# A change to a kernel

A Trainium2 kernel in raw Bass. Each change is traced through the code before it is run; then its result is given, and at the end why.

## The inputs

From the reference program:

~~~python
D_MODEL = 1024
BATCH = 1
SEQ = 512
DEPTH = 1
DEC_BATCH = 8
DEC_SEQ = 1
PAST_LEN = 2048
PAGE_SIZE = 128
MLA_HEADS = 16
Q_LORA = 384
KV_LORA = 256
NOPE_DIM = 64
ROPE_DIM = 32
V_DIM = 64
ROPE_THETA = 10000.0
Q_BLOCK = 128
SM_SCALE = 1.0 / math.sqrt(NOPE_DIM + ROPE_DIM)
SSM_EXPAND = 2
D_INNER = SSM_EXPAND * D_MODEL
SSM_HEAD_DIM = 64
SSM_HEADS = D_INNER // SSM_HEAD_DIM
SSM_GROUPS = 8
HEADS_PER_GROUP = SSM_HEADS // SSM_GROUPS
D_STATE = 128
CONV_W = 4
CONV_DIM = D_INNER + 2 * SSM_GROUPS * D_STATE
SSD_CHUNK = 128
D_FF = 4 * D_MODEL
EPS = 1e-6
IN_SPLITS = (Q_LORA, KV_LORA, ROPE_DIM, D_INNER, CONV_DIM, SSM_HEADS, D_MODEL, D_MODEL)
D_IN_PROJ = sum(IN_SPLITS)
kernel_name = "hybrid_mla_ssd_gated_decode_step"
~~~

The reference program's inputs, by name, type and shape:

~~~text
x_prompt: float32 [1, 512, 1024]
x_sample: float32 [8, 1, 1024]
cache_kv_latent: float32 [1, 160, 128, 256]
cache_k_rope: float32 [1, 160, 128, 32]
state_ssm: float32 [1, 8, 32, 64, 128]
state_conv: float32 [1, 8, 3, 4096]
page_table: int32 [8, 16]
w_in: float32 [1, 1024, 8896]
g_pre_mix: float32 [1, 1024]
g_q: float32 [1, 384]
w_uq: float32 [1, 384, 16, 96]
g_kv: float32 [1, 256]
w_uk: float32 [1, 256, 16, 64]
w_uv: float32 [1, 256, 16, 64]
w_conv: float32 [1, 4, 4096]
b_conv: float32 [1, 4096]
dt_bias: float32 [1, 32]
a_log: float32 [1, 32]
d_skip: float32 [1, 32]
g_ssm: float32 [1, 2048]
w_br_attn: float32 [1, 1024, 1024]
w_br_ssm: float32 [1, 2048, 1024]
w_out: float32 [1, 1024, 1024]
g_post_mix: float32 [1, 1024]
g_pre_mlp: float32 [1, 1024]
w_up: float32 [1, 1024, 4096]
w_down: float32 [1, 4096, 1024]
g_post_mlp: float32 [1, 1024]
~~~

## The kernel

This version passes the check below. Parts that the changes do not touch are left out, as marked.

~~~python
import numpy as np
import concourse.bass as bass
from concourse import mybir
from contextlib import ExitStack
F32 = mybir.dt.float32
F32R = mybir.dt.float32r
I32 = mybir.dt.int32
ALU = mybir.AluOpType
ACT = mybir.ActivationFunctionType
AX = mybir.AxisListType
P = 128
D_MODEL, SEQ, NB = 1024, 512, 8
T = SEQ + NB
# ... lines 14 to 23 left out
CHUNK = 128
NCH = SEQ // CHUNK
KT = D_MODEL // P
TOKT = 65
# ... lines 28 to 49 left out
LIN_N = LIN_F + KT
LIN_G = LIN_N + 2
LIN_H = LIN_G + 8 * 12
CH_C = len(PRE_CH)
CH_D = CH_C + len(FIRST_CH) + 7 * len(STEADY_CH) + len(LAST_CH)
CH_OV = CH_D + 2 * NB
CH_E = CH_OV + 2
CH_F = CH_E + KT
CH_G = CH_F + KT
N_CHUNKS = CH_G + 8 * 8
# ... lines 60 to 63 left out
        self.index, self.slot, self.turn = index, slot, turn
    def next(self):
        return Place(self.index + 1, 1 - self.slot, self.turn + self.slot)
def fixed(n):
    return Place(n, n % 2, n // 2)
def looped(base, per, i, k):
    return Place(i * per + (base + k), (base + k) % 2, i * (per // 2) + (base + k) // 2)
def c_place(base, first, steady, last, i, name):
    if isinstance(i, int) and i == 0:
        return fixed(base + first.index(name))
    start = base + len(first)
    if isinstance(i, int) and i == GROUPS:
        return fixed(start + 7 * len(steady) + last.index(name))
# ... lines 77 to 84 left out
    def link(self, ins):
        self.local += 1
        ins.then_inc(self.sem, 1)
        self.eng.wait_ge(self.sem, self.i * self.per + (self.base + self.local))
# ... lines 89 to 97 left out
SEMAPHORES = """w_loaded0 w_loaded1 w_split w_used w_hi_done dve_chain act_chain lin_done lin_free
    x_in consts_in ones_set pe_gate sp_gate act_gate exp_alog sq_x stat_done rstd_diag norm_val norm_hi act_ready
    dt_raw kpe_ready lat_sq sp_ln cs_ready rows_tr rows_ready kv_val kv_out kpe_out arena_free
    hist_in conv_out raw_act conv_acc conv_tanh xc_ready qbd_hi_s q_ready k_act v_act
    sdm_ready sdec_mm st_in0 st_in1 st_new st_out0 st_out1 scores max_bias exp_done prob_ready
    pt_done pt_ready pv_done o_ready csm_ready a_row a_seg a_exp b_ready y_done state_ready state_out
# ... lines 104 to 110 stand in the diff
                    ("gpostmlp", 8), ("dskip", 16), ("dtbias", 1), ("alog", 1), ("conv", 8 * 4 * 5)):
        SMALL[name] = (at, n)
        at += n
    return at
N_SMALL = _lay_small()
def build_layer(nc, d, o):
    ctx = ExitStack()
    with ctx:
# ... lines 119 to 122 left out
        w_stage = sb("w_stage", [P, 2, 1024])
        w_hi = sb("w_hi", [P, 2, 1024], F32R)
        w_lo = sb("w_lo", [P, 2, 1024], F32R)
# ... lines 126 to 167 left out
        def part(n, pat=None, **kw):
            v = arena[:, at[0]:at[0] + n]
            at[0] += n
            assert at[0] <= ARENA, at[0]
            return v.rearrange(pat, **kw) if pat else v
        x_sb = part(KT * T, "p (k t) -> p k t", k=KT)
        sq = part(KT * T, "p (k t) -> p k t", k=KT)
        lat = part(5 * T, "p (k t) -> p k t", k=5)
        dtw = part(5 * T, "p (k t) -> p k t", k=5)
        at[0] = 0
        raw = part(4 * RAWW, "p (k t) -> p k t", k=4)
        Kt = part(2 * T, "p (h t) -> p h t", h=2)
        xc = part(4 * CONVW, "p (k t) -> p k t", k=4)
        cacc_flat = part(2 * CONVW)
        cacc = cacc_flat.rearrange("p (k t) -> p k t", k=2)
        sC = cacc_flat[:, 0:NB * STATE].rearrange("p (b n) -> p b n", b=NB)
        sz = part(2 * T, "p (k t) -> p k t", k=2)
        yT = part(2 * T, "p (k t) -> p k t", k=2)
        state = part(256)
        sT = arena[:, at[0]:at[0] + 1024].rearrange("p (b n) -> p b n", b=NB)
        sqg = arena[:, at[0]:at[0] + 2 * T].rearrange("p (k t) -> p k t", k=2)
        seg = part(512, "p (h l) -> p h l", h=HPG)
        ecs = part(512, "p (h l) -> p h l", h=HPG)
        rtmp = arena[:, at[0]:at[0] + T]
        Mt = part(512, "p (h l) -> p h l", h=HPG)
        Cx = part(512, "p (h l) -> p h l", h=HPG)
        xdt = part(256)
        xdte = part(256)
        Brow = part(128)
        V = part(512, "p (c v) -> p c v", c=NCH)
        Pq = part(1024, "p (u s) -> p u s", u=2)
        PT = part(512)
        sS = part(2048, "p (t b n) -> p t b n", t=2, b=NB)
        Qt = part(2 * T, "p (h t) -> p h t", h=2)
        at[0] = 0
        kT0 = part(PAGES * 256, "p (j c) -> p j c", j=PAGES)
        kT1 = o_attn[:, :, :].rearrange("p k t -> p (k t)").rearrange("p (j c) -> p j c", j=PAGES)
        kr = part(PAGES * 256, "p (j c) -> p j c", j=PAGES)
        ropek = part(PAGES * PAGE, "p (j t) -> p j t", j=PAGES)
        Pexp = part(PAST + 4)
        PTs = part(256, "p (j h) -> p j h", j=PAGES)
        sga = part(KT * T, "p (k t) -> p k t", k=KT)
        tg = diag_flat
        ol_sb = diag_flat[0:16, 0:256]
        at[0] = 0
        x2 = part(KT * T, "p (k t) -> p k t", k=KT)
        etmp = arena[:, at[0]:at[0] + 2 * T].rearrange("p (k t) -> p k t", k=2)
# ... lines 215 to 220 stand in the diff
            a, _ = SMALL[name]
            return small[:, bass.ds(k + a, 1)] if not isinstance(k, int) else small[:, a + k:a + k + 1]
        def lin_cols(pl, lo=0, hi=P):
# ... lines 224 to 226 left out
        def at_g(ap3, g):
            if isinstance(g, int):
                return ap3[:, g, :]
            return ap3[:, bass.ds(g, 1), :].rearrange("p a b -> p (a b)")
# ... lines 231 to 236 left out
        S = {n: sem(n) for n in SEMAPHORES}
        block = ctx.enter_context(nc.Block())
        @block.sync
        def _(sp):
            def load_chunk(n, slot):
                sp.dma_start(w_stage[:, slot, :],
                             d["wall"][bass.ds(n, 1), :, :].rearrange("a p c -> p (a c)") if not isinstance(n, int)
                             else d["wall"][n, :, :]).then_inc(S[f"w_loaded{slot}"], 16)
            def next_chunk(n, slot):
                sp.wait_ge(S["w_split"], n - 1)
                load_chunk(n, slot)
            def stream(first, last):
                pairs = (last - first) // 2
                with sp.Fori(0, pairs) as i:
                    for j in range(2):
                        next_chunk(i * 2 + (first + j), (first + j) % 2)
                if (last - first) % 2:
                    next_chunk(last - 1, (last - 1) % 2)
            for k in range(4):
                sp.dma_start(x_sb[:, 2 * k:2 * k + 2, :], d["xT"][:, 2 * k:2 * k + 2, :]).then_inc(S["x_in"], 16)
# ... lines 257 to 281 left out
            with sp.Fori(1, NB // 2) as i:
# ... lines 283 to 289 left out
            sp.wait_ge(S["lin_free"], LIN_OV)
            for k in range(4):
                sp.dma_start(x2[:, 2 * k:2 * k + 2, :], d["xT"][:, 2 * k:2 * k + 2, :]).then_inc(S["x_again"], 16)
            stream(CH_F, N_CHUNKS)
            for k in range(KT):
                sp.wait_ge(S["y_val"], k + 1)
                sp.dma_start(o["yT"][:, k, :], mix[:, k, :]).then_inc(S["y_out"], 16)
# ... lines 297 to 307 stand in the diff
                if not isinstance(pl.index, int) or pl.index >= 2:
                    pe.wait_ge(S["lin_free"], pl.index - 1)
# ... lines 310 to 316 stand in the diff
                n = len(offs)
                first = True
# ... lines 319 to 324 stand in the diff
                                           r[:, hf * HALF:(hf + 1) * HALF],
                                           start=(k == 0 and p == 0), stop=(k == n - 1 and p == 2))
                            if first and opens:
                                open_chunk(ch, mm)
                            first = False
                mm.then_inc(S["lin_done"], 1)
            def act_rhs(n=KT):
                return [(act_hi[:, k, :], act_lo[:, k, :]) for k in range(n)]
            def mid_rhs(a, n):
                return [(mid_hi[:, k, :], mid_lo[:, k, :]) for k in range(a, a + n)]
            def statistics(out, src, n):
                for c in range(8):
                    for k in range(n):
                        mm = pe.matmul(out[:, c:c + 1], src[:, k, TOKT * c:TOKT * (c + 1)], ones[:, 0:1],
                                       start=(k == 0), stop=(k == n - 1))
                return mm
            def broadcast_stat(pl):
                free_slot(pl)
                for hf in range(2):
                    mm = pe.matmul(lin[:, pl.slot, hf, 0:HALF], ones[0:TOKT, :], diag[0:TOKT, 4 * hf:4 * hf + 4, :],
                                   start=True, stop=True)
                mm.then_inc(S["lin_done"], 1)
# ... lines 347 to 359 stand in the diff
            statistics(Pb[0:TOKT, 0, 0:8], sq[:, 3:5, :], 2).then_inc(S["stat_done"], 1)
            pe.wait_ge(S["rstd_diag"], 2)
            broadcast_stat(fixed(7))
# ... lines 363 to 365 left out
            for c in range(NCH):
                pe.transpose(Pb[:, 3, 32 * c:32 * c + 32], cs3[:, CHUNK * c:CHUNK * (c + 1)], ident[0:32, 0:32])
            for c in range(NCH):
                tr = pe.transpose(Pb[:, 3, 128 + 32 * c:160 + 32 * c], dtw[0:32, 0, CHUNK * c:CHUNK * (c + 1)],
                                  ident[0:32, 0:32])
            tr.then_inc(S["rows_tr"], 1)
            def group(i):
# ... lines 373 to 375 left out
                def project(name, between=None):
                    if has_in:
                        linear(c_lin(i, name), c_chunk(i, name), K8, act_rhs(), between=between)
# ... lines 379 to 382 left out
                def scores(u):
# ... lines 384 to 386 left out
                    pe.matmul(Pb[:, pb, 0:(q + 1) * P], Qt[0:96, h, q * P:(q + 1) * P], Kt[0:96, h, 0:(q + 1) * P],
                              start=True, stop=False)
                    pe.matmul(Pb[:, pb, q * P:(q + 1) * P], ident[:, :], amask[:, :],
                              start=False, stop=True).then_inc(S["scores"], 1)
                def transposes(u):
                    q, pb = u % 4, u % 2
                    pe.wait_ge(S["prob_ready"], g * 8 + (u + 1))
                    for j in range(q + 1):
                        tr = pe.transpose(Pb[:, 2, j * P:(j + 1) * P], Pq[:, pb, j * P:(j + 1) * P], ident[:, :])
                    tr.then_inc(S["pt_done"], 1)
                def values(u):
                    h, q, pb = u // 4, u % 4, u % 2
                    pe.wait_ge(S["pt_ready"], g * 8 + (u + 1))
                    for j in range(q + 1):
                        mm = pe.matmul(Pb[64 * h:64 * h + 64, pb, 0:P], V[:, j, 64 * h:64 * h + 64],
# ... lines 402 to 413 left out
                def scan_back(c):
# ... lines 415 to 417 left out
                    for h in range(HPG):
                        out = Pb[64 * (h % 2):64 * (h % 2) + 64, 3, P * (h // 2):P * (h // 2) + P]
# ... lines 420 to 422 left out
                    pe.matmul(Pb[:, 3, 256:512], Brow[:, :], xdte[:, :], start=True, stop=True
                              ).then_inc(S["y_done"], 1)
                pe.wait_ge(S["act_ready"], KT + 5)
                for h in range(2):
                    linear(c_lin(i, f"uq{h}"), c_chunk(i, "UQ"), [k * 256 + h * P for k in range(3)], mid_rhs(0, 3),
                           opens=(h == 0))
                ch = c_chunk(i, "UKV")
# ... lines 430 to 444 left out
                pe.wait_ge(S["lin_free"], c_lin(i, "uq1").index + 1)
# ... lines 446 to 465 left out
                pe.wait_ge(S["lin_free"], c_lin(i, "uv").index + 1)
# ... lines 467 to 489 left out
                statistics(Pb[0:TOKT, 2, 0:8], sqg, 2).then_inc(S["g_stat"], 1)
# ... lines 491 to 502 left out
            def row(i, odd):
# ... lines 504 to 515 left out
                for n in range(4):
                    for k in range(2):
                        pe.matmul(Pb[0:16, n, :], qlb[:, k, :], (kT0, kT1)[odd][:, 4 * n:4 * n + 4, k * P:(k + 1) * P],
                                  start=(k == 0), stop=False)
                    mm = pe.matmul(Pb[0:16, n, :], qpb[lo:lo + 32, :], ropek[lo:lo + 32, 4 * n:4 * n + 4, :],
                                   start=False, stop=True)
                mm.then_inc(S["sc_done"], 1)
                for j, name in enumerate(("ga", "gb")):
                    linear(pl_of(name), looped(CH_D, 4, i, 2 * odd + j), K8, act_rhs())
# ... lines 525 to 534 left out
                pe.wait_ge(S["lin_free"], pl_of("PT").index + 1)
# ... lines 536 to 544 left out
                pe.wait_ge(S["lin_free"], pl_of("OL").index + 1)
# ... lines 546 to 550 left out
            with pe.Fori(0, NB // 2) as i:
# ... lines 552 to 556 left out
            for pr in range(8):
                ch = fixed(CH_OV + pr // 4)
                if pr % 4 == 0:
                    pe.wait_ge(S["w_split"], ch.index + 1)
                for k in range(2):
# ... lines 562 to 564 left out
                    for n, (w, r) in enumerate(((w_hi, view[0]), (w_hi, view[1]), (w_lo, view[0]))):
                        mm = pe.matmul(lin[:, pl.slot, 0, 16 * pr:16 * pr + 16], w[:, ch.slot, off:off + P], r,
                                       start=(k == 0 and n == 0), stop=(k == 1 and n == 2))
                        if pr % 4 == 0 and k == 0 and n == 0:
                            open_chunk(ch, mm)
# ... lines 570 to 572 left out
            with pe.Fori(0, KT // 2) as i:
                for j in range(2):
                    linear(looped(LIN_E, 2, i, j), looped(CH_E, 2, i, j), K8, mid_rhs(0, KT))
            pe.wait_ge(S["mg_ready"], KT)
# ... lines 577 to 600 stand in the diff
                    up(lambda k: looped(la, 24, i, k), lambda k: looped(ca, 16, i, k))
                    down(lambda k: looped(la + 4, 24, i, k), lambda k: looped(ca + 4, 16, i, k), j, i * 2 + j)
            la, ca = LIN_G + 4 + 72, CH_G + 4 + 48
# ... lines 604 to 611 stand in the diff
        def _(act):
            chain = Chain(act, S["act_chain"])
            def done(pl):
                act.wait_ge(S["lin_done"], pl.index + 1)
            def round_chunk(ch):
                act.wait_ge(S[f"w_loaded{ch.slot}"], ch.turn * 16 + 16)
# ... lines 618 to 626 stand in the diff
            round_chunk(fixed(0))
            for k in range(KT):
                act.wait_ge(S["norm_val"], k + 1)
                act.activation(act_hi[:, k, :], sq[:, k, :], ACT.Copy).then_inc(S["norm_hi"], 1)
            round_chunk(fixed(1))
# ... lines 632 to 634 left out
            for k in range(5):
                round_chunk(fixed(2 + k))
                done(fixed(2 + k))
                act.activation(cols(sq[:, k, :]), lin_cols(fixed(2 + k)), ACT.Square).then_inc(S["lat_sq"], 1)
# ... lines 639 to 641 left out
            for k in range(5):
                act.wait_ge(S["norm_val"], KT + k + 1)
                act.activation(mid_hi[:, k, :], sq[:, k, :], ACT.Copy).then_inc(S["norm_hi"], 1)
            act.dma_start(o["kvT"], sq[:, 3:5, :]).then_inc(S["kv_out"], 16)
# ... lines 646 to 651 left out
            def group(i):
# ... lines 653 to 664 left out
                def raw_evac(k, between=None):
                    if has_in:
                        round_chunk(c_chunk(i, IN_LIN[k]).next())
                    if between:
                        between()
# ... lines 670 to 675 left out
                def z_evac():
                    for k in range(2):
                        pl = c_lin(i, f"z{k}")
                        if not has_rest:
                            round_chunk(c_chunk(i, f"z{k}").next())
# ... lines 681 to 683 left out
                def conv_tanh(k):
                    act.wait_ge(S["conv_acc"], i * 4 + (k + 1))
                    act.activation(xc[:, k, :], cacc[:, k % 2, :], ACT.Tanh).then_inc(S["conv_tanh"], 1)
                def finish_inputs():
                    if has_rest:
# ... lines 689 to 697 stand in the diff
                    for t in range(2):
                        if has_rest:
                            act.wait_ge(S[f"st_out{t}"], i * 16)
                        src = d["state"][:, bass.ds(i * 4 + 2 * t, 2), :, :] if has_rest \
                            else d["state"][:, 2 * t:2 * t + 2, :, :]
                        act.dma_start(sS[:, t], src.rearrange("b h p n -> (h p) b n")).then_inc(S[f"st_in{t}"], 16)
                if not has_rest:
# ... lines 705 to 711 stand in the diff
                    q, pb = u % 4, u % 2
                    act.wait_ge(S["max_bias"], g * 8 + (u + 1))
                    act.activation(Pq[:, pb, 0:(q + 1) * P], Pb[:, pb, 0:(q + 1) * P], ACT.Exp,
                                   bias=sm[:, 2 + pb:3 + pb], scale=SM_SCALE, accum_out=sm[:, 4 + pb:5 + pb]
                                   ).then_inc(S["exp_done"], 1)
                round_chunk(c_chunk(i, "UKV"))
# ... lines 718 to 724 left out
                round_chunk(c_chunk(i, "UKV").next())
# ... lines 726 to 735 left out
                def weights_out(u):
                    q = u % 4
                    act.wait_ge(S["pt_done"], g * 8 + (u + 1))
                    act.activation(PT[:, 0:(q + 1) * P], Pb[:, 2, 0:(q + 1) * P], ACT.Copy).then_inc(S["pt_ready"], 1)
                def output_out(u):
                    h, q, pb = u // 4, u % 4, u % 2
                    act.wait_ge(S["pv_done"], g * 8 + (u + 1))
                    act.activation(at_g(o_attn[64 * h:64 * h + 64], g)[:, q * P:(q + 1) * P],
                                   Pb[64 * h:64 * h + 64, pb, 0:P], ACT.Copy).then_inc(S["o_ready"], 1)
                for c in range(NCH):
# ... lines 746 to 756 left out
                    if c < NCH - 1:
                        raw_evac(c + 1, between=lambda: weights_out(u))
                    else:
                        if has_in:
                            round_chunk(c_chunk(i, "z1"))
                        weights_out(u)
                    output_out(u)
                    if has_in and c == NCH - 1:
                        round_chunk(c_chunk(i, "z1").next())
# ... lines 766 to 778 left out
                act.activation(sqg[:, :, :], yT[:, :, :], ACT.Square).then_inc(S["sqg_ready"], 1)
# ... lines 780 to 809 left out
            round_chunk(fixed(CH_D + 1))
            per = len(ROW_LIN)
            def row(b, last):
# ... lines 813 to 815 left out
                act.activation(Pexp[0:16, 0:PAST], Pb[0:16, :, :].rearrange("p a b -> p (a b)"), ACT.Exp,
# ... lines 817 to 821 left out
                act.activation(cols(at_g(sga, b)), lin_cols(pl_of("ga")), ACT.Tanh, scale=0.5
# ... lines 823 to 825 left out
                round_chunk(looped(CH_D, 2, b, 2))
                if not last:
# ... lines 828 to 830 left out
                    round_chunk(looped(CH_D, 2, b, 3))
            with act.Fori(0, NB - 1) as b:
                row(b, False)
            row(NB - 1, True)
            act.wait_ge(S["lin_free"], LIN_OV)
            act.activation(olat_hi[:, :], olat[:, :, :, :].rearrange("p k b h -> p (k b h)"), ACT.Copy
                           ).then_inc(S["olat_hi_s"], 1)
            round_chunk(fixed(CH_OV + 1))
            round_chunk(fixed(CH_E))
# ... lines 840 to 843 left out
            with act.Fori(0, KT // 2) as i:
                for j in range(2):
                    round_chunk(looped(CH_E, 2, i, j + 1))
                    act.wait_ge(S["mg_val"], i * 2 + (j + 1))
                    act.activation(at_g(act_hi, i * 2 + j), etmp[:, j, :], ACT.Copy).then_inc(S["mg_hi"], 1)
            with act.Fori(0, KT // 2) as i:
                for j in range(2):
                    pl = looped(LIN_F, 2, i, j)
                    round_chunk(looped(CH_F, 2, i, j + 1))
                    done(pl)
                    act.activation(cols(at_g(sq2, i * 2 + j)), lin_cols(pl), ACT.Square).then_inc(S["mix_sq"], 1)
            for k in range(KT):
                act.wait_ge(S["x2_val"], k + 1)
                act.activation(sq2[:, k, :], x2[:, k, :], ACT.Square).then_inc(S["x2_sq"], 1)
            for k in range(KT):
                act.wait_ge(S["h_val"], k + 1)
                act.activation(act_hi[:, k, :], mix[:, k, :], ACT.Copy).then_inc(S["h_hi"], 1)
            def up(lin_at, ch_at, blk_slot):
                for j in range(4):
                    pl = lin_at(j)
                    round_chunk(ch_at(j + 1))
                    done(pl)
                    act.activation(cols(relu[:, j % 2, :]), lin_cols(pl), ACT.Relu).then_inc(S["relu_a"], 1)
                    act.wait_ge(S["lin_free"], pl.index + 1)
                    act.activation(mid_hi[:, 4 * blk_slot + j, :], relu[:, j % 2, :], ACT.Copy
                                   ).then_inc(S["f_hi"], 1)
            def down(ch_at, n=4):
                for j in range(n):
                    round_chunk(ch_at(j + 1))
            up(lambda j: fixed(LIN_G + j), lambda j: fixed(CH_G + j), 0)
            with act.Fori(0, 3) as i:
                for j in range(2):
                    la, ca = LIN_G + 4 + 12 * j, CH_G + 4 + 8 * j
                    up(lambda k: looped(la, 24, i, k), lambda k: looped(ca, 16, i, k), 1 - j)
                    down(lambda k: looped(ca + 4, 16, i, k))
            ca = CH_G + 4 + 48
# ... lines 880 to 887 stand in the diff
            chain = Chain(dve, S["dve_chain"])
            link = chain.link
            def done(pl):
                dve.wait_ge(S["lin_done"], pl.index + 1)
            def inverse_rms(src, mean_scale, signal):
                ms, y, t = st[0:TOKT, 0, :], st[0:TOKT, 1, :], st[0:TOKT, 2, :]
                link(dve.tensor_scalar(ms, src, mean_scale, EPS, ALU.mult, ALU.add))
                link(dve.tensor_single_scalar(y.bitcast(I32), ms.bitcast(I32), 1, ALU.logical_shift_right))
                link(dve.tensor_scalar(y.bitcast(I32), y.bitcast(I32), -1.0, float(0x5f3759df), ALU.mult, ALU.add))
                for _ in range(3):
                    link(dve.tensor_tensor(t, y, y, ALU.mult))
                    link(dve.scalar_tensor_tensor(t, t, -0.5, ms, ALU.mult, ALU.mult))
                    link(dve.scalar_tensor_tensor(y, t, 1.5, y, ALU.add, ALU.mult))
                dve.tensor_tensor(diag[0:TOKT], repeat(ident[0:TOKT, 0:TOKT], 8), spread(y, TOKT), ALU.mult
                                  ).then_inc(signal, 1)
            def normed(n, src, gain, pl, val, hi_of, lo_of, s_val, s_hi, s_ready, base):
                done(pl)
                def low(k):
                    dve.wait_ge(s_hi, base + k + 1)
                    dve.tensor_tensor(lo_of(k), val(k), hi_of(k).bitcast(F32), ALU.subtract).then_inc(s_ready, 1)
# ... lines 908 to 913 left out
                dve.nop().then_inc(S["lin_free"], 1)
# ... lines 915 to 918 left out
            dve.wait_ge(S["consts_in"], 16 * 6)
            for name in ("conv", "gssm", "gpost"):
                a, n = SMALL[name]
# ... lines 922 to 927 stand in the diff
                   lambda k: act_hi[:, k, :], lambda k: act_lo[:, k, :],
                   S["norm_val"], S["norm_hi"], S["act_ready"], 0)
            done(fixed(1))
            link(dve.tensor_tensor(cols(x_sb[64:96, 7, :]), lin_cols(fixed(1), 96, 128), cols(ropet[96:128, :]), ALU.mult))
            link(dve.tensor_tensor(cols(Kt[64:96, 0, :]), lin_cols(fixed(1), 64, 96), cols(ropet[64:96, :]), ALU.mult))
            link(dve.tensor_tensor(Kt[64:96, 0, :], Kt[64:96, 0, :], x_sb[64:96, 7, :], ALU.add))
            dve.tensor_copy(Kt[64:96, 1, :], Kt[64:96, 0, :])
            dve.wait_ge(S["dt_raw"], 1)
            dve.tensor_copy(kpe_s[64:96, :], Kt[64:96, 0, SEQ:T]).then_inc(S["lin_free"], 1)
            for k in range(5):
                done(fixed(2 + k))
                dve.wait_ge(S["lat_sq"], k + 1)
                dve.tensor_copy(cols(lat[:, k, :]), lin_cols(fixed(2 + k))).then_inc(S["lin_free"], 1)
            dve.wait_ge(S["stat_done"], 2)
            inverse_rms(Pb[0:TOKT, 2, 8:16], 1.0 / Q_LORA, S["rstd_diag"])
            normed(3, lambda k: lat[:, k, :], lambda k: small_of("gq", k), fixed(7), lambda k: sq[:, k, :],
                   lambda k: mid_hi[:, k, :], lambda k: mid_lo[:, k, :],
                   S["norm_val"], S["norm_hi"], S["act_ready"], KT)
            dve.wait_ge(S["stat_done"], 3)
            inverse_rms(Pb[0:TOKT, 0, 0:8], 1.0 / KV_LORA, S["rstd_diag"])
            normed(2, lambda k: lat[:, 3 + k, :], lambda k: small_of("gkv", k), fixed(8), lambda k: sq[:, 3 + k, :],
                   lambda k: mid_hi[:, 3 + k, :], lambda k: mid_lo[:, 3 + k, :],
                   S["norm_val"], S["norm_hi"], S["act_ready"], KT + 3)
            dve.tensor_copy(ckv_s[:, :, :], sq[:, 3:5, SEQ:T])
            dve.wait_ge(S["sp_ln"], 1)
            x_, e_, u_, l_, m_ = [dtw[0:32, k, :] for k in range(5)]
            link(dve.tensor_scalar(u_, e_, 1.0, -1.0, ALU.add, ALU.add))
            link(dve.tensor_scalar(m_, u_, 0.0, None, ALU.is_equal))
            link(dve.tensor_tensor(u_, u_, m_, ALU.add))
            link(dve.tensor_tensor(l_, l_, m_, ALU.add))
# ... lines 958 to 960 left out
            link(dve.scalar_tensor_tensor(x_, x_, 0.0, l_, ALU.max, ALU.add))
# ... lines 962 to 964 left out
            for c in range(NCH):
                last = dve.tensor_tensor_scan(cs3[:, CHUNK * c:CHUNK * (c + 1)], m_[:, 0:CHUNK],
                                              u_[:, CHUNK * c:CHUNK * (c + 1)], 0.0, ALU.mult, ALU.add)
            last.then_inc(S["cs_ready"], 1)
            dve.wait_ge(S["rows_tr"], 1)
            dve.tensor_copy(rows[:, :, :, :].rearrange("p a c h -> p (a c h)"), Pb[:, 3, 0:256]
# ... lines 971 to 975 left out
            def group(i):
# ... lines 977 to 979 left out
                def raw_samples(k):
                    if has_in:
# ... lines 982 to 986 left out
                        dve.tensor_copy(raw[:, k, SAMP0 + 3:RAWW:4], lin[:, pl.slot, 1, HALF - NB:HALF]
                                        ).then_inc(S["lin_free"], 1)
                def z_gate():
                    for k in range(2):
                        dve.wait_ge(S["z_tanh"], i * 2 + (k + 1))
                        pl = c_lin(i, f"z{k}")
                        dve.scalar_tensor_tensor(cols(sz[:, k, :]), cols(sz[:, k, :]), 1.0, lin_cols(pl),
                                                 ALU.add, ALU.mult).then_inc(S["lin_free"], 1)
                def conv(k, half=None):
# ... lines 996 to 998 left out
                    if half != 1:
                        dve.wait_ge(S["lin_free"], c_lin(i, IN_LIN[k]).index + 1)
# ... lines 1001 to 1004 left out
                        link(dve.tensor_scalar(a, raw[:, k, 0:CONVW], tap(0), tap(4), ALU.mult, ALU.add))
                        link(dve.scalar_tensor_tensor(a, raw[:, k, 1:1 + CONVW], tap(1), a, ALU.mult, ALU.add))
                    if half != 0:
                        link(dve.scalar_tensor_tensor(a, raw[:, k, 2:2 + CONVW], tap(2), a, ALU.mult, ALU.add))
                        dve.scalar_tensor_tensor(a, raw[:, k, 3:3 + CONVW], tap(3), a, ALU.mult, ALU.add
                                                 ).then_inc(S["conv_acc"], 1)
                def silu(k):
                    dve.wait_ge(S["conv_tanh"], i * 4 + (k + 1))
                    dve.scalar_tensor_tensor(xc[:, k, :], xc[:, k, :], 1.0, cacc[:, k % 2, :], ALU.add, ALU.mult
                                             ).then_inc(S["xc_ready"], 1)
# ... lines 1015 to 1025 stand in the diff
                def masked_decay(c):
                    dve.tensor_tensor(csm[:, :, :], repeat(cs3[:, CHUNK * c:CHUNK * (c + 1)], HPG),
                                      spread(onehot, CHUNK), ALU.mult).then_inc(S["csm_ready"], 1)
                def row_max(u):
                    q, pb = u % 4, u % 2
                    dve.wait_ge(S["scores"], g * 8 + (u + 1))
                    link(dve.reduce_max(sm[:, pb:pb + 1], Pb[:, pb, 0:(q + 1) * P], AX.X))
# ... lines 1033 to 1040 left out
                def scan_front(c):
# ... lines 1042 to 1045 left out
                    link(dve.tensor_tensor(seg[:, :, :], lin[:, pl.slot, 0, :].rearrange("p (h l) -> p h l", h=HPG),
                                           spread(rows[:, 0, c, heads], CHUNK), ALU.subtract))
# ... lines 1048 to 1057 left out
                    dve.tensor_tensor(Mt[:, :, :], repeat(lin[:, pl.slot, 1, 384:512], HPG), seg[:, :, :], ALU.mult
                                      ).then_inc(S["lin_free"], 1)
# ... lines 1060 to 1063 left out
                def scan_back(c):
                    dve.wait_ge(S["y_done"], g * 4 + (c + 1))
                    for t in range(2):
                        y = dve.scalar_tensor_tensor(yT[:, t, CHUNK * c:CHUNK * (c + 1)],
                                                     xc[:, t, CHUNK * c:CHUNK * (c + 1)], small_of("dskip", g * 2 + t),
                                                     Pb[:, 3, P * t:P * (t + 1)], ALU.mult, ALU.add)
                    if c == 0:
                        dve.tensor_copy(state[:, :], Pb[:, 3, 256:512]).then_inc(S["state_ready"], 1)
# ... lines 1072 to 1076 left out
                    dve.tensor_tensor(state[:, :], state[:, :], Pb[:, 3, 256:512], ALU.add
# ... lines 1078 to 1082 left out
                for h in range(2):
# ... lines 1084 to 1087 left out
                    link(dve.tensor_tensor(Qt[64:96, h, :], Qt[64:96, h, :], rtmp[64:96, :], ALU.add))
                    dve.wait_ge(S["qbd_hi_s"], g * 2 + (h + 1))
                    dve.tensor_tensor(qbd_lo[64 * h:64 * h + 64, 8 * h:8 * h + 8],
                                      lin[0:64, pl.slot, 1, HALF - NB:HALF],
                                      qbd_hi[64 * h:64 * h + 64, 8 * h:8 * h + 8].bitcast(F32), ALU.subtract
                                      ).then_inc(S["lin_free"], 1)
# ... lines 1094 to 1098 left out
                dve.tensor_copy(cols(Kt[0:64, 1, :]), lin_cols(pl, 64, 128)).then_inc(S["lin_free"], 1)
# ... lines 1100 to 1102 left out
                dve.tensor_copy(V[:, 2:4, :], lin[:, pl.slot, 0, 256:512].rearrange("p (c v) -> p c v", c=2)
                                ).then_inc(S["lin_free"], 1)
# ... lines 1105 to 1109 left out
                cp.then_inc(S["lin_free"], 1)
# ... lines 1111 to 1123 left out
                for t in range(2):
                    link(dve.tensor_tensor(sT[:, :, :], bB, spread(dtx[:, t, :], STATE), ALU.mult))
                    dve.tensor_tensor(sS[:, t], sS[:, t], sT[:, :, :], ALU.add).then_inc(S["st_new"], 1)
                    dve.wait_ge(S["st_new"], g * 2 + (t + 1))
                dve.nop().then_inc(S["lin_free"], 1)
                raw_samples(0)
                row_max(0)
                def sample_y(t):
# ... lines 1132 to 1137 left out
                    if t == 1:
                        dve.nop().then_inc(S["lin_free"], 1)
# ... lines 1140 to 1179 left out
                dve.nop().then_inc(S["lin_free"], 1)
# ... lines 1181 to 1183 left out
                for m in range(8):
                    pl = c_lin(i, f"s{m}")
                    done(pl)
                    dve.tensor_tensor(cols(acc[:, m, :]), cols(acc[:, m, :]), lin_cols(pl), ALU.add
                                      ).then_inc(S["lin_free"], 1)
# ... lines 1189 to 1205 left out
            def row(i, odd):
# ... lines 1207 to 1216 left out
                link(dve.reduce_max(sms[0:16, 0:1], Pb[0:16, :, :].rearrange("p a b -> p (a b)"), AX.X))
# ... lines 1218 to 1220 left out
                dve.tensor_copy(Pexp[0:16, PAST:PAST + 1], lin[0:16, pl.slot, 0, 0:1]).then_inc(S["lin_free"], 1)
                dve.tensor_scalar(sms[0:16, 2:3], sms[0:16, 1:2], -SM_SCALE, None, ALU.mult).then_inc(S["s_bias"], 1)
                dve.wait_ge(S["s_exp"], b + 1)
                link(dve.tensor_tensor(sms[0:16, 4:5], sms[0:16, 3:4], Pexp[0:16, PAST:PAST + 1], ALU.add))
# ... lines 1225 to 1228 left out
                dve.nop().then_inc(S["lin_free"], 1)
                dve.wait_ge(S["gb_tanh"], b + 1)
                dve.scalar_tensor_tensor(at_g(acc, b), tg[:, :], 1.0, at_g(acc, b), ALU.add, ALU.mult
                                         ).then_inc(S["lin_free"], 1)
                pl = pl_of("PT")
                done(pl)
                dve.tensor_copy(PTs[:, :, :], lin[:, pl.slot, 0, 0:256].rearrange("p (j h) -> p j h", j=PAGES)
                                ).then_inc(S["lin_free"], 1)
                pl = pl_of("OL")
                done(pl)
                dve.wait_ge(S["lin_free"], pl_of("gb").index + 1)
                dve.tensor_scalar(ol_sb, lin[0:16, pl.slot, 0, 0:256], sms[0:16, 5:6], None, ALU.mult
                                  ).then_inc(S["lin_free"], 1)
# ... lines 1242 to 1244 left out
                for k in range(2):
                    ol = dve.scalar_tensor_tensor(olat[:, k, one, :].rearrange("p o h -> p (o h)"), pnb[:, :],
                                                  ckv_s[:, k, one], lin[:, pl.slot, 0, 16 * k:16 * k + 16],
                                                  ALU.mult, ALU.add)
                ol.then_inc(S["lin_free"], 1)
            with dve.Fori(0, NB // 2) as i:
# ... lines 1251 to 1255 left out
            dve.tensor_tensor(olat_lo[:, :], olat[:, :, :, :].rearrange("p k b h -> p (k b h)"),
                              olat_hi[:, :].bitcast(F32), ALU.subtract).then_inc(S["olat_ready"], 1)
            for h in range(2):
                dve.wait_ge(S["ov_hi"], h + 1)
                src = lin[64 * h:64 * h + 64, LIN_OV % 2, 0, 0:128].rearrange("p (k b h) -> p k b h", k=8, h=2)
                dve.tensor_tensor(mid_lo[64 * h:64 * h + 64, :, SEQ:T], src[:, :, :, h],
                                  mid_hi[64 * h:64 * h + 64, :, SEQ:T].bitcast(F32), ALU.subtract
                                  ).then_inc(S["ov_ready"], 1)
            dve.wait_ge(S["ov_ready"], 2)
            dve.nop().then_inc(S["lin_free"], 1)
            with dve.Fori(0, KT // 2) as i:
                for j in range(2):
# ... lines 1268 to 1270 left out
                    dve.scalar_tensor_tensor(cols(etmp[:, j, :]), cols(at_g(sga, m)), 1.0, lin_cols(pl),
                                             ALU.add, ALU.mult).then_inc(S["lin_free"], 1)
                    dve.wait_ge(S["lin_free"], pl.index + 1)
                    dve.tensor_tensor(etmp[:, j, :], etmp[:, j, :], at_g(acc, m), ALU.add).then_inc(S["mg_val"], 1)
                    dve.wait_ge(S["mg_hi"], i * 2 + (j + 1))
# ... lines 1276 to 1286 stand in the diff
            pl = fixed(LIN_N)
            done(pl)
            for k in range(KT):
                link(dve.scalar_tensor_tensor(cols(mix[:, k, :]), cols(mix[:, k, :]), small_of("gpost", k),
                                              lin_cols(pl), ALU.mult, ALU.mult))
                dve.tensor_tensor(x2[:, k, :], x2[:, k, :], mix[:, k, :], ALU.add).then_inc(S["x2_val"], 1)
            dve.nop().then_inc(S["lin_free"], 1)
            dve.wait_ge(S["n_stat"], 2)
            inverse_rms(Pb[0:TOKT, 0, 8:16], 1.0 / D_MODEL, S["n_diag"])
            normed(KT, lambda k: x2[:, k, :], lambda k: small_of("gpremlp", k), fixed(LIN_N + 1), lambda k: mix[:, k, :],
                   lambda k: act_hi[:, k, :], lambda k: act_lo[:, k, :], S["h_val"], S["h_hi"], S["h_ready"], 0)
            def up(lin_at, blk_slot, blk):
                for j in range(4):
                    pl = lin_at(j)
                    dve.wait_ge(S["relu_a"], blk * 4 + (j + 1))
                    dve.tensor_tensor(cols(relu[:, j % 2, :]), lin_cols(pl), cols(relu[:, j % 2, :]), ALU.mult
                                      ).then_inc(S["lin_free"], 1)
                    dve.wait_ge(S["f_hi"], blk * 4 + (j + 1))
# ... lines 1305 to 1316 stand in the diff
                    la = LIN_G + 4 + 12 * j
                    up(lambda k: looped(la, 24, i, k), 1 - j, i * 2 + (j + 1))
                    down(lambda k: looped(la + 4, 24, i, k))
# ... lines 1320 to 1326 stand in the diff
            done(pl)
            for k in range(KT):
                link(dve.scalar_tensor_tensor(cols(mix[:, k, :]), cols(acc[:, k, :]), small_of("gpostmlp", k),
                                              lin_cols(pl), ALU.mult, ALU.mult))
                dve.tensor_tensor(mix[:, k, :], mix[:, k, :], x2[:, k, :], ALU.add).then_inc(S["y_val"], 1)
# ... lines 1332 to 1336 left out
def weight_stream(w_in, w_uq, w_uk, w_uv, w_br_attn, w_br_ssm, w_out, w_up, w_down):
    b = np.cumsum([0, Q_LORA, KV_LORA, ROPE, D_INNER, CONV_DIM, SSM_HEADS, D_MODEL, D_MODEL])
    w = {n: w_in[:, b[k]:b[k + 1]] for k, n in enumerate(["q", "kv", "pe", "z", "xbc", "dt", "ga", "gb"])}
    wall = np.zeros((N_CHUNKS, P, 1024), np.float32)
# ... lines 1341 to 1390 left out
    def up(blk):
        for j in range(4):
            put(cols_of(w_up, (4 * blk + j) * P))
    def down(blk):
        for m in range(4):
            put(tiles(w_down[512 * blk:512 * blk + 512, 256 * m:256 * m + 256]))
# ... lines 1397 to 1403 left out
def lay_out(x):
# ... lines 1405 to 1409 left out
    ch = {"x0": 0, "x1": P}
# ... lines 1411 to 1475 left out
~~~

## The check

Each version is built for the chip and then run in the instruction-level simulator with its race detector on. The run must end, and the outputs must be finite and agree with the reference within bounds. A version can fail by a data race, a semaphore race, a deadlock, NaN or inf, wrong values, a read of memory that it has not written, or a refusal by the build. The simulator fills memory that was never written with NaN and refuses most reads of bytes that still belong to an earlier tile.

## Change 1, to the kernel above

~~~diff
--- before.py
+++ after.py
@@ -104,7 +104,7 @@
     yg_ready sqg_ready g_stat g_diag g_val g_hi g_ready z_tanh groups_over
     oa_hi oa_ready pg_k0 pg_k1 pg_r qb_ready sc_done s_bias s_exp  pn_ready ga_tanh gb_tanh
     olat_hi_s olat_ready ov_hi ov_ready mg_val mg_hi mg_ready
-    mix_sq x_again n_stat n_diag x2_val x2_sq h_val h_hi h_ready relu_a f_hi f_ready acc_sq y_val y_out""".split()
+    x_sum mix_sum x2_sum acc_sum mix_sq x_again n_stat n_diag x2_val x2_sq h_val h_hi h_ready relu_a f_hi f_ready acc_sq y_val y_out""".split()
 def _lay_small():
     at = 0
     for name, n in (("gpre", 8), ("gq", 3), ("gkv", 2), ("gssm", 16), ("gpost", 8), ("gpremlp", 8),
@@ -215,6 +215,7 @@
         mix = part(KT * T, "p (k t) -> p k t", k=KT)
         sq2 = part(KT * T, "p (k t) -> p k t", k=KT)
         relu = part(2 * T + 68)[:, 68:].rearrange("p (k t) -> p k t", k=2)
+        sqsum = part(T, "p (k t) -> p k t", k=1)
         lin = ctx.enter_context(nc.psum_tensor("lin", [P, 2, 2, 512], F32))
         Pb = ctx.enter_context(nc.psum_tensor("Pb", [P, 4, 512], F32))
         def small_of(name, k=0):
@@ -297,11 +298,23 @@
             sp.wait_ge(S["y_out"], 16 * KT)
         @block.gpsimd
         def _(pool):
-            with pool.Fori(0, N_CHUNKS // 2) as i:
-                for j in range(2):
-                    pool.wait_ge(S["w_hi_done"], i * 2 + (j + 1))
-                    pool.tensor_tensor(w_lo[:, j, :], w_stage[:, j, :], w_hi[:, j, :].bitcast(F32), ALU.subtract
-                                       ).then_inc(S["w_split"], 1)
+            def split(first, last):
+                with pool.Fori(0, (last - first) // 2) as i:
+                    for j in range(2):
+                        slot = (first + j) % 2
+                        pool.wait_ge(S["w_hi_done"], i * 2 + (first + j + 1))
+                        pool.tensor_tensor(w_lo[:, slot, :], w_stage[:, slot, :], w_hi[:, slot, :].bitcast(F32),
+                                           ALU.subtract).then_inc(S["w_split"], 1)
+            split(0, CH_G)
+            pool.wait_ge(S["n_stat"], 1)
+            for k in range(KT):
+                pool.wait_ge(S["x2_sq"], k + 1)
+                if k == 0:
+                    pool.tensor_copy(sqsum[:, 0, :], sq2[:, 0, :]).then_inc(S["x2_sum"], 1)
+                else:
+                    pool.wait_ge(S["x2_sum"], k)
+                    pool.tensor_tensor(sqsum[:, 0, :], sqsum[:, 0, :], sq2[:, k, :], ALU.add).then_inc(S["x2_sum"], 1)
+            split(CH_G, N_CHUNKS)
         @block.tensor
         def _(pe):
             def free_slot(pl):
@@ -310,7 +323,7 @@
             def open_chunk(ch, first_matmul):
                 if not isinstance(ch.index, int) or ch.index >= 1:
                     first_matmul.then_inc(S["w_used"], 1)
-            def linear(pl, ch, offs, rhs, opens=True, between=None):
+            def linear(pl, ch, offs, rhs, opens=True, between=None, rhs_ready=None):
                 if opens:
                     pe.wait_ge(S["w_split"], ch.index + 1)
                 free_slot(pl)
@@ -319,6 +332,8 @@
                 for k, (off, (rh, rl)) in enumerate(zip(offs, rhs)):
                     if between and k == 3 * n // 4:
                         between()
+                    if rhs_ready:
+                        pe.wait_ge(rhs_ready, k + 1)
                     for w, r, p in ((w_hi, rh, 0), (w_hi, rl, 1), (w_lo, rh, 2)):
                         for hf in range(2):
                             mm = pe.matmul(lin[:, pl.slot, hf, 0:HALF], w[:, ch.slot, off:off + P],
@@ -347,13 +362,12 @@
             K8 = [k * P for k in range(KT)]
             pe.wait_ge(S["ones_set"], 1)
             pe.wait_ge(S["consts_in"], 16 * 6)
-            pe.wait_ge(S["sq_x"], 2)
-            statistics(Pb[0:TOKT, 2, 0:8], sq, KT).then_inc(S["stat_done"], 1)
+            pe.wait_ge(S["x_sum"], 1)
+            statistics(Pb[0:TOKT, 2, 0:8], sq, 2).then_inc(S["stat_done"], 1)
             pe.wait_ge(S["rstd_diag"], 1)
             broadcast_stat(fixed(0))
-            pe.wait_ge(S["act_ready"], KT)
             for k in range(6):
-                linear(fixed(1 + k), fixed(k), K8, act_rhs())
+                linear(fixed(1 + k), fixed(k), K8, act_rhs(), rhs_ready=S["act_ready"] if k == 0 else None)
             pe.wait_ge(S["lat_sq"], 3)
             statistics(Pb[0:TOKT, 2, 8:16], sq[:, 0:3, :], 3).then_inc(S["stat_done"], 1)
             pe.wait_ge(S["lat_sq"], 5)
@@ -577,24 +591,23 @@
             with pe.Fori(0, KT // 2) as i:
                 for j in range(2):
                     linear(looped(LIN_F, 2, i, j), looped(CH_F, 2, i, j), K8, act_rhs())
-            pe.wait_ge(S["mix_sq"], KT)
-            statistics(Pb[0:TOKT, 0, 0:8], sq2, KT).then_inc(S["n_stat"], 1)
+            pe.wait_ge(S["mix_sum"], KT)
+            statistics(Pb[0:TOKT, 0, 0:8], sqsum, 1).then_inc(S["n_stat"], 1)
             pe.wait_ge(S["n_diag"], 1)
             broadcast_stat(fixed(LIN_N))
-            pe.wait_ge(S["x2_sq"], KT)
-            statistics(Pb[0:TOKT, 0, 8:16], sq2, KT).then_inc(S["n_stat"], 1)
+            pe.wait_ge(S["x2_sum"], KT)
+            statistics(Pb[0:TOKT, 0, 8:16], sqsum, 1).then_inc(S["n_stat"], 1)
             pe.wait_ge(S["n_diag"], 2)
             broadcast_stat(fixed(LIN_N + 1))
-            pe.wait_ge(S["h_ready"], KT)
-            def up(lin_at, ch_at):
+            def up(lin_at, ch_at, first=False):
                 for j in range(4):
-                    linear(lin_at(j), ch_at(j), K8, act_rhs())
+                    linear(lin_at(j), ch_at(j), K8, act_rhs(), rhs_ready=S["h_ready"] if first and j == 0 else None)
             def down(lin_at, ch_at, blk_slot, blk):
                 pe.wait_ge(S["f_ready"], blk * 4 + 4)
                 for m in range(8):
                     linear(lin_at(m), ch_at(m // 2), [k * 256 + (m % 2) * P for k in range(4)],
                            mid_rhs(4 * blk_slot, 4), opens=(m % 2 == 0))
-            up(lambda j: fixed(LIN_G + j), lambda j: fixed(CH_G + j))
+            up(lambda j: fixed(LIN_G + j), lambda j: fixed(CH_G + j), first=True)
             with pe.Fori(0, 3) as i:
                 for j in range(2):
                     la, ca = LIN_G + 4 + 12 * j, CH_G + 4 + 8 * j
@@ -604,8 +617,8 @@
             up(lambda k: fixed(la + k), lambda k: fixed(ca + k))
             down(lambda k: fixed(la + 4 + k), lambda k: fixed(ca + 4 + k), 0, 6)
             down(lambda k: fixed(la + 12 + k), lambda k: fixed(ca + 8 + k), 1, 7)
-            pe.wait_ge(S["acc_sq"], KT)
-            statistics(Pb[0:TOKT, 0, 0:8], sq2, KT).then_inc(S["n_stat"], 1)
+            pe.wait_ge(S["acc_sum"], KT)
+            statistics(Pb[0:TOKT, 0, 0:8], sqsum, 1).then_inc(S["n_stat"], 1)
             pe.wait_ge(S["n_diag"], 3)
             broadcast_stat(fixed(LIN_H))
         @block.scalar
@@ -618,9 +631,9 @@
                 if not (isinstance(ch.index, int) and ch.index < 2):
                     act.wait_ge(S["w_used"], ch.index - 1)
                 act.activation(w_hi[:, ch.slot, :], w_stage[:, ch.slot, :], ACT.Copy).then_inc(S["w_hi_done"], 1)
-            for k in range(2):
+            for k in range(4):
                 act.wait_ge(S["x_in"], 16 * 4)
-                act.activation(sq[:, 4 * k:4 * k + 4, :], x_sb[:, 4 * k:4 * k + 4, :], ACT.Square
+                act.activation(sq[:, 2 * k:2 * k + 2, :], x_sb[:, 2 * k:2 * k + 2, :], ACT.Square
                                ).then_inc(S["sq_x"], 1)
             act.wait_ge(S["consts_in"], 16 * 6)
             act.activation(ahead[:, :], small_of("alog")[0:32, :], ACT.Exp).then_inc(S["exp_alog"], 1)
@@ -689,9 +702,6 @@
                         conv_tanh(2)
                         round_chunk(c_chunk(i, "SB").next())
                         conv_tanh(3)
-                    else:
-                        for k in range(4):
-                            conv_tanh(k)
                     act.wait_ge(S["lin_free"], c_lin(i, "c").index + 1)
                     act.dma_start(o["convT"][bass.ds(i, 1)].rearrange("a p k c -> p (a k) c") if has_rest
                                   else o["convT"][0], raw[:, :, SEQ:RAWW]).then_inc(S["conv_out"], 16)
@@ -705,7 +715,10 @@
                     history()
                     for k in range(4):
                         raw_evac(k)
+                        if k:
+                            conv_tanh(k - 1)
                     z_evac()
+                    conv_tanh(3)
                     finish_inputs()
                     return
                 def exponent(u):
@@ -880,8 +893,8 @@
             up(lambda k: fixed(LIN_G + 76 + k), lambda k: fixed(ca + k), 1)
             down(lambda k: fixed(ca + 4 + k))
             down(lambda k: fixed(ca + 8 + k), 3)
-            act.wait_ge(S["lin_free"], LIN_H)
             for k in range(KT):
+                act.wait_ge(S["lin_free"], LIN_H - KT + k + 1)
                 act.activation(sq2[:, k, :], acc[:, k, :], ACT.Square).then_inc(S["acc_sq"], 1)
         @block.vector
         def _(dve):
@@ -922,6 +935,12 @@
                 link(dve.tensor_scalar(small[:, a:a + n], small[:, a:a + n], 0.5, None, ALU.mult))
             dve.wait_ge(S["exp_alog"], 1)
             link(dve.tensor_scalar(ahead[:, :], ahead[:, :], -1.0, None, ALU.mult))
+            for k in range(1, 4):
+                dve.wait_ge(S["sq_x"], k + 1)
+                add = dve.tensor_tensor(sq[:, 0:2, :], sq[:, 0:2, :], sq[:, 2 * k:2 * k + 2, :], ALU.add)
+                if k < 3:
+                    link(add)
+            add.then_inc(S["x_sum"], 1)
             dve.wait_ge(S["stat_done"], 1)
             inverse_rms(Pb[0:TOKT, 2, 0:8], 1.0 / D_MODEL, S["rstd_diag"])
             normed(KT, lambda k: x_sb[:, k, :], lambda k: small_of("gpre", k), fixed(0), lambda k: sq[:, k, :],
@@ -1015,11 +1034,10 @@
                 if not has_rest:
                     for k in range(4):
                         raw_samples(k)
-                    z_gate()
-                    for k in range(4):
                         if k:
                             silu(k - 1)
                         conv(k)
+                    z_gate()
                     silu(3)
                     return
                 onehot = ident[0:32, bass.ds(g * 4, 4)]
@@ -1276,11 +1294,15 @@
                     dve.tensor_tensor(at_g(act_lo, m), etmp[:, j, :], at_g(act_hi, m).bitcast(F32), ALU.subtract
                                       ).then_inc(S["mg_ready"], 1)
             dve.memset(acc[:, :, :], 0.0)
+            link(dve.memset(sqsum[:, 0, :], 0.0))
             with dve.Fori(0, KT // 2) as i:
                 for j in range(2):
                     pl = looped(LIN_F, 2, i, j)
                     dve.wait_ge(S["mix_sq"], i * 2 + (j + 1))
                     dve.tensor_copy(cols(at_g(mix, i * 2 + j)), lin_cols(pl)).then_inc(S["lin_free"], 1)
+                    dve.tensor_tensor(sqsum[:, 0, :], sqsum[:, 0, :], at_g(sq2, i * 2 + j), ALU.add
+                                      ).then_inc(S["mix_sum"], 1)
+                    dve.wait_ge(S["mix_sum"], i * 2 + (j + 1))
             dve.wait_ge(S["n_stat"], 1)
             inverse_rms(Pb[0:TOKT, 0, 0:8], 0.25 / D_MODEL, S["n_diag"])
             dve.wait_ge(S["x_again"], 16 * 4)
@@ -1305,12 +1327,24 @@
                     dve.tensor_tensor(mid_lo[:, 4 * blk_slot + j, :], relu[:, j % 2, :],
                                       mid_hi[:, 4 * blk_slot + j, :].bitcast(F32), ALU.subtract
                                       ).then_inc(S["f_ready"], 1)
-            def down(lin_at):
+            def square_sum(k):
+                dve.wait_ge(S["acc_sq"], k + 1)
+                if k == 0:
+                    dve.tensor_copy(sqsum[:, 0, :], sq2[:, 0, :]).then_inc(S["acc_sum"], 1)
+                else:
+                    dve.tensor_tensor(sqsum[:, 0, :], sqsum[:, 0, :], sq2[:, k, :], ALU.add
+                                      ).then_inc(S["acc_sum"], 1)
+                dve.wait_ge(S["acc_sum"], k + 1)
+            def down(lin_at, last=False):
                 for m in range(8):
                     pl = lin_at(m)
                     done(pl)
                     dve.tensor_tensor(cols(acc[:, m, :]), cols(acc[:, m, :]), lin_cols(pl), ALU.add
                                       ).then_inc(S["lin_free"], 1)
+                    if last and m:
+                        square_sum(m - 1)
+                if last:
+                    square_sum(7)
             up(lambda j: fixed(LIN_G + j), 0, 0)
             with dve.Fori(0, 3) as i:
                 for j in range(2):
@@ -1320,7 +1354,7 @@
             la = LIN_G + 76
             up(lambda k: fixed(la + k), 1, 7)
             down(lambda k: fixed(la + 4 + k))
-            down(lambda k: fixed(la + 12 + k))
+            down(lambda k: fixed(la + 12 + k), last=True)
             dve.wait_ge(S["n_stat"], 3)
             inverse_rms(Pb[0:TOKT, 0, 0:8], 1.0 / D_MODEL, S["n_diag"])
             pl = fixed(LIN_H)
~~~

### Trace

1. The diff in order.
- Four semaphores are added: `x_sum`, `mix_sum`, `x2_sum`, `acc_sum`.
- `sqsum` is added, 520 fp32 columns of the arena after `relu`.
- Pool: the loop becomes `split(0, CH_G)`, a running sum of squares of x2, then `split(CH_G, N_CHUNKS)`.
- PE: `linear` gains `rhs_ready`, and the first statistics read `sq` over 2 tiles after `x_sum`.
- PE: the three later statistics read `sqsum`, and the first `up` waits on `h_ready` per k.
- ACT: the squares of x are done in four pieces. In the first group `conv_tanh` is interleaved. The final squares wait for `LIN_H - KT + k + 1`.
- DVE: adds for `x_sum`, reordered conv/z work, a memset and adds for `mix_sum`, and `square_sum` inside the last `down`.

2. Space and aliasing of `sqsum`. The layout is x2 0..4160, mix ..8320, sq2 ..12480, relu ..13588, sqsum 13588..14108. The row-phase layout already needs 4096+4096+2048+2052+256+4160 = 16708 columns, so the new part fits. Does it hit live bytes? `sga` starts at 12548, so `sga[:, 2, :]` is exactly 13588..14108. Its last reader is the DVE gate for m=2, followed on DVE by `dve.wait_ge(S["lin_free"], pl.index + 1)`. The memset comes after that loop, so this is ordered.

3. Start of the kernel. DVE waits `sq_x` 2, 3, 4 and adds each pair of tiles into `sq[:, 0:2]`. The first two adds are linked and the last raises `x_sum`. PE waits for 1 and sums two tiles. DVE rewrites `sq` only after `stat_done` 1. The values and order hold.

4. `rhs_ready` for linear 1. PE waits `act_ready` 1 to 8, one per k, and DVE raises it in k order in `low`. Chunk 0 is rounded by ACT before the norm copies, so `w_split` 1 arrives without depending on this linear. No cycle appears here. The first `up` has the same shape with `h_ready`.

5. First group. DVE runs samples(0), conv(0), samples(1), silu(0), conv(1), and so on. ACT runs evac(0), evac(1), tanh(0), evac(2), tanh(1), evac(3), tanh(2), z, tanh(3). silu(0) needs tanh(0), which needs evac(1) and conv(0), both available. `cacc[:, 0]` is rewritten by conv(2) after silu(0). DVE's `z_gate` precedes silu(3), and ACT's z work does not wait for `z_gate`. The printed parts close. Parts of `conv`, `raw_evac` and the guards on the arena are left out.

6. Pool split in two. `CH_G` must be even: N_CHUNKS = CH_G + 64, and the old loop over `N_CHUNKS // 2` pairs had to cover every chunk. Slots are therefore j, and the waits are i*2+j+1 and then CH_G+i*2+j+1. Can pausing Pool block anyone? While it pauses, chunks up to CH_G-1 are split. ACT's last rounding in the F loop is chunk CH_G. That needs `w_used` CH_G-1, raised when PE opens chunk CH_G-1, which is already split. ACT then reaches `x2_sq`, and DVE and PE use no chunk there. The pause ends.

7. Sharing of `sqsum`. DVE's adds raise `mix_sum` and each is awaited on DVE. PE waits for 8, reads, and raises `n_stat` 1. Pool waits for `n_stat` 1 before its copy and waits `x2_sum` k between adds, so the Q7 cores' lack of mutual ordering does not matter. PE waits for `x2_sum` 8 and raises `n_stat` 2, which DVE awaits before `normed`, long before `square_sum(0)`. All operands are SBUF, which Pool may use. This chain is ordered.

8. The last `down`: can DVE's new waits block PE? Let L = LIN_H and ca = CH_G+52, so the chunks are ca+8..ca+11 and the linears L-8..L-1. DVE now does:
- m=0: add, `lin_free` = L-7.
- m=1: add, `lin_free` = L-6, then `square_sum(0)`, which begins with `dve.wait_ge(S["acc_sq"], k + 1)`, so acc_sq >= 1.
- The add for m=2 comes only after this.

9. Who raises `acc_sq`? ACT does, in the final loop, whose first wait is L-8+0+1 = L-7, already met. ACT first has to finish `down(lambda k: fixed(ca + 8 + k), 3)`, which rounds ca+9, ca+10 and ca+11. Rounding ca+11 carries `act.wait_ge(S["w_used"], ch.index - 1)`, so w_used >= ca+10.

10. When does `w_used` reach ca+10? Chunk 0 does not count and each later chunk adds one when its first matmul completes, so the value is ca+10 when chunk ca+10 is opened. PE uses `ch_at(m // 2)`, so ca+8+2 is opened by linear m=4. That linear has index L-4, and `free_slot` makes it wait for `lin_free` >= pl.index-1 = L-5. The value L-5 is DVE's increment for m=2.

11. The circle is: DVE before m=2 waits for acc_sq 1. ACT before acc_sq waits for w_used ca+10. PE before opening ca+10 waits for lin_free L-5. DVE gives L-5 only at m=2. Could another increment fill `lin_free`? The scheme gives n+1 after linear n, and the passing code's final ACT wait for L matches that total, so the value stands at L-6. Could ACT have rounded ca+11 sooner? PE can finish m=2 and m=3 after m=0 and m=1 are freed, opening ca+9. That lets ca+10 be rounded but leaves `w_used` at ca+9. In the earlier code DVE went on adding without waiting for ACT, so the rounding could proceed.

12. The remaining hunks change nothing here. ACT's per-k waits are individually right, since `acc[:, k, :]` is final at L-8+k+1, and PE waits `acc_sum` 8 before its read.

13. Weighing. The arena alias, the Pool pause and the shared `sqsum` are ordered by printed waits. The three-way cycle in the last `down` depends on no timing and is met on every schedule. No earlier certain fault was found. The forecast is a hang near the end of the kernel, with DVE on `acc_sq`, ACT on `w_used` and PE on `lin_free`.

Verdict before the run: it deadlocks (chance of passing: 3 in 100).

### Result

The version deadlocked.

~~~text
DeadlockException: Deadlock detected!
simulate(): machine quiescent with 51 timeline(s) still parked — deadlock:
  core 0 I-1623: parked on SemWait { wait: SyncWait { sync_type: semaphore, id: 211, ant_name: Some("y_val"), wait_mode: sem_ge_imm, wait_value: Some(1), wait_reg: None }, receive_overhead_ns: 0 }
  core 0 I-1696: parked on SemWait { wait: SyncWait { sync_type: semaphore, id: 104, ant_name: Some("w_hi_done"), wait_mode: sem_ge_reg, wait_value: None, wait_reg: Some("Pool_tmp_1693") }, receive_overhead_ns: 35 }
  core 0 I-5910: parked on SemWait { wait: SyncWait { sync_type: semaphore, id: 108, ant_name: Some("lin_free"), wait_mode: sem_ge_imm, wait_value: Some(375), wait_reg: None }, receive_overhead_ns: 29 }
~~~

## Trying a fix

Steps 8 to 11 found this. The PE line's `lin_free` 375 is likely step 10's L-5, as `LIN_H` rests on left-out lines. The `w_hi_done` line is Pool's in `split`. The DVE and ACT waits are not among the three printed timelines of 51. `square_sum(0)` must follow the m=2 add.

~~~diff
--- before.py
+++ after.py
@@ -1342,7 +1342,8 @@
                     dve.tensor_tensor(cols(acc[:, m, :]), cols(acc[:, m, :]), lin_cols(pl), ALU.add
                                       ).then_inc(S["lin_free"], 1)
-                    if last and m:
-                        square_sum(m - 1)
+                    if last and m > 1:
+                        square_sum(m - 2)
                 if last:
+                    square_sum(6)
                     square_sum(7)
             up(lambda j: fixed(LIN_G + j), 0, 0)
~~~

The m=2 add now gives `lin_free` L-5 before DVE waits on `acc_sq`. PE can open ca+10, ACT can round ca+11 and then square tile 0. Each later square needs only adds already issued. The sums still cover k 0 to 7 once, so `acc_sum` reaches 8. No space or semaphore changes. The remaining risk is a race or wrong value in another hunk that the deadlock hid, which the printed waits make unlikely. Chance of passing: 90 in 100.

The patched version passed the check.

The pass confirms that the wait on `acc_sq` before the m=2 add was the fault, and no second one showed; the patched version was not run on a chip. The patch cures the cycle and gives up one add of overlap: three sums, for k 5, 6 and 7, now follow the last add, where the change had two. ACT's rounding of ca+11 could instead have been placed after its first square. No run tested the other hunks alone.

## Why change 1 failed

The rule comes from the code: an engine's in-order stream must not wait for an event that its own later instruction has to enable. Before the change, DVE's last `down` waited only for `lin_done`. Its adds depended on ACT's roundings through PE, but no add depended on ACT's squares, which come after all the roundings.

A chip was not run, but the waits are unsatisfiable there too. The Trainium skill's page on debugging hangs lists unsatisfiable semaphore waits as a cause of hangs.

The trace in hindsight. The forecast was right, and steps 8 to 11 decided it. Recounted for step 2: 4160·3 + 1108 = 13588 for `sqsum`, and 12548 + 1040 = 13588 for `sga` tile 2. Step 5 rested partly on left-out lines of `conv`, `raw_evac` and `z_evac`, and step 2 on the left-out lines that set `m`. The patched version keeps the Pool split, the shared `sqsum` and the first-group order, so its pass settles those doubts for the simulator. The trace named no second fault, and none showed.

To carry over. When a consumer engine gains a wait inside a loop that also frees slots, follow the awaited engine's earlier instructions in program order, weight-rounding waits included, and check that none needs a slot freed by a later trip of that loop.
